# A change to a kernel

A Trainium2 kernel in Tile. Each change is traced through the code before it is run; then its result is given, and at the end why.

## The inputs

From the reference program:

~~~python
D_MODEL = 1024
BATCH = 1
SEQ = 512
DEPTH = 2
EPS = 1e-6
NEG_INF = -1e30
FORCED_SCORE = 1e9
NSA_HEADS = 8
NSA_KV_GROUPS = 2
NSA_HEAD_DIM = 64
CMP_BLOCK = 32
CMP_STRIDE = 16
CMP_HIDDEN = 256
SEL_BLOCK = 64
SEL_TOP_N = 16
WINDOW = 512
NSA_Q_BLOCK = 64
MLA_HEADS = 8
MLA_Q_RANK = 256
MLA_KV_RANK = 128
MLA_NOPE_DIM = 64
MLA_ROPE_DIM = 32
MLA_V_DIM = 64
ROPE_THETA = 10000.0
ATTN_Q_BLOCK = 128
REL_BUCKETS = 32
REL_MAX_DIST = 128
CONV_WIDTH = 3
D_FF = 2816
N_EXPERTS = 8
TOP_K = 2
D_FF_EXPERT = 1408
MOE_ROW_BLOCK = 256
NSA_Q_W = NSA_HEADS * NSA_HEAD_DIM
NSA_KV_W = NSA_KV_GROUPS * NSA_HEAD_DIM
NSA_GATE_W = NSA_HEADS * 3
EVEN_IN_SIZES = (NSA_Q_W,) + (NSA_KV_W,) * 6 + (NSA_GATE_W, MLA_Q_RANK, MLA_KV_RANK, MLA_ROPE_DIM)
EVEN_IN_W = sum(EVEN_IN_SIZES)
MIX_OUT_W = NSA_HEADS * NSA_HEAD_DIM + MLA_HEADS * MLA_V_DIM
kernel_name = 'hybrid_nsa_mla_shortconv_moe'
~~~

The reference program's inputs, by name, type and shape:

~~~text
x: float32 [1, 512, 1024]
rel_bias: float32 [32, 8]
ev_mix_norm: float32 [1, 1024]
ev_w_in: float32 [1, 1024, 1720]
nsa_q_norm: float32 [1, 64]
nsa_k_norm: float32 [1, 3, 64]
nsa_cmp_pos: float32 [1, 2, 32, 64]
nsa_cmp_w1: float32 [1, 2, 2048, 256]
nsa_cmp_w2: float32 [1, 2, 256, 64]
mla_cq_norm: float32 [1, 256]
mla_ckv_norm: float32 [1, 128]
mla_w_uq: float32 [1, 256, 768]
mla_w_ukv: float32 [1, 128, 1024]
mla_q_norm: float32 [1, 96]
mla_k_norm: float32 [1, 96]
ev_w_out: float32 [1, 1024, 1024]
ev_ffn_norm: float32 [1, 1024]
ffn_w_gate: float32 [1, 1024, 2816]
ffn_w_up: float32 [1, 1024, 2816]
ffn_w_down: float32 [1, 2816, 1024]
od_mix_norm: float32 [1, 1024]
od_w_in: float32 [1, 1024, 3072]
conv_w: float32 [1, 3, 1024]
od_w_out: float32 [1, 1024, 1024]
od_ffn_norm: float32 [1, 1024]
moe_w_router: float32 [1, 1024, 8]
moe_b_router: float32 [1, 8]
moe_w_gate: float32 [1, 8, 1024, 1408]
moe_w_up: float32 [1, 8, 1024, 1408]
moe_w_down: float32 [1, 8, 1408, 1024]
~~~

## The kernel

This version passes the check below. Parts that the changes do not touch are left out, as marked.

~~~python
import math
from contextlib import ExitStack
from itertools import count
import numpy as np
import concourse.bass as bass
import concourse.tile as tile
from concourse import mybir
from concourse.bass import ds
from concourse.masks import make_identity
from concourse._compat import with_exitstack
F32 = mybir.dt.float32
F32R = mybir.dt.float32r
# ... lines 13 to 15 left out
OP = mybir.AluOpType
AX = mybir.AxisListType
PSUM = bass.MemoryType.PSUM
DRAM = bass.MemoryType.DRAM
ET = mybir.EngineType
T = 512
D = 1024
NT = T // 128
KD = D // 128
# ... lines 25 to 27 left out
EPS = 1e-6
BIG = 1e30
FF = 2816
NF = FF // 128
E = 8
FE = 1408
NFE = FE // 128
XT = 32
AHEAD = 2
# ... lines 37 to 42 stand in the diff
CW = 2048
PW = 1024
IN_GROUPS = ((0, 512), (512, 512), (1024, 256), (1280, 440))
MOE_GROUPS = ((0, 512), (512, 512), (1024, 384))
DN_BLOCKS = ((0, 4), (4, 4), (8, 3))
def ffn_order():
    order, waiting = [], []
    for f in range(NF):
        order.append(("up", f))
        if f % 2 == 1:
            if waiting:
                order.append(("down", waiting.pop(0)))
            if f % 4 == 1:
                waiting.append((0, 2) if f == 1 else (f - 3, 4))
# ... lines 57 to 61 left out
def _pair(ws):
    return np.concatenate([_kblocks(w, w.shape[1]).reshape(128, -1) for w in ws], axis=1).reshape(-1)
def lay_out(i):
# ... lines 65 to 67 left out
    a["w_ev_in"] = np.concatenate([_kblocks(w[kb * 512:(kb + 1) * 512, c:c + n], n)
                                   for c, n in IN_GROUPS for kb in range(2)])
    w = f["nsa_cmp_w1"][0]
    a["w_cmp1"] = np.concatenate([_kblocks(w[s, kb * 1024:(kb + 1) * 1024], 256)
                                  for s in range(2) for kb in range(2)])
# ... lines 73 to 78 left out
    a["w_ev_out"] = np.concatenate([_kblocks(w[kb * 512:(kb + 1) * 512, c:c + 512], 512)
                                    for kb in range(2) for c in (0, 512)])
    w = f["od_w_out"][0]
    a["w_od_out"] = np.concatenate([_kblocks(w[kb * 512:(kb + 1) * 512, c:c + 512], 512)
                                    for c in (0, 512) for kb in range(2)])
    col = lambda w, j: w[:, j * 128:(j + 1) * 128]
    g, u = f["ffn_w_gate"][0], f["ffn_w_up"][0]
    a["w_gu"] = np.concatenate([_pair([col(g, j), col(u, j)]) for j in range(NF)])
    w = [col(f["od_w_in"][0], b * KD + j) for j in range(KD) for b in (1, 2, 0)]
    a["w_od_in"] = np.concatenate([_pair(w[j:j + 2]) for j in range(0, 3 * KD, 2)])
    w = f["ffn_w_down"][0]
    a["w_down"] = np.concatenate([_kblocks(w[r:r + 256], D) for r in range(0, FF, 256)])
    for name, src in (("w_eg", "moe_w_gate"), ("w_eu", "moe_w_up")):
        w = f[src][0]
        a[name] = np.stack([np.concatenate([_kblocks(w[e, kb * 512:(kb + 1) * 512, c:c + n], n)
                                            for c, n in MOE_GROUPS for kb in range(2)]) for e in range(E)])
# ... lines 95 to 114 left out
PP_GQ, PP_GK, PP_CQ, PP_CKV, PP_MQ, PP_MK, PP_POS, PP_CONV, PP_WR = 0, 1, 4, 6, 7, 8, 9, 41, 65
# ... lines 116 to 153 left out
class Buf:
    def __init__(self, region, shape, dtype):
        self.region, self.shape, self.dtype = region, shape, dtype
        self.log, self.tile, self.before, self.over = [], None, None, False
        self.last, region.last = region.last, self
# ... lines 159 to 179 left out
class View:
    def __init__(self, buf, part, cut):
        self.buf, self.part, self.cut = buf, part, cut
# ... lines 183 to 186 left out
class Region:
    def __init__(self, pool, tag):
        self.pool, self.tag, self.last = pool, tag, None
    def buf(self, shape, dtype=F32):
        return Buf(self, shape, dtype)
class Ring:
    def __init__(self, *regions):
        self.regions, self.n = regions, 0
# ... lines 195 to 197 left out
class Plan:
    RATE = {"PE": (0.01, 2400.0), "ACT": (0.052, 1200.0), "DVE": (0.069, 960.0), "POOL": (0.15, 476.0),
            "DMA": (0.0, 720.0)}
    WAIT = {("PE", "PE"): 0.06, ("ACT", "ACT"): 0.04, ("DVE", "DVE"): 0.13, ("POOL", "POOL"): 0.1,
            ("PE", "ACT"): 0.2, ("PE", "DVE"): 0.2, ("ACT", "PE"): 0.28, ("DVE", "PE"): 0.25,
            ("ACT", "DVE"): 0.14, ("DVE", "ACT"): 0.12, ("ACT", "POOL"): 0.16, ("DVE", "POOL"): 0.16,
            ("POOL", "ACT"): 0.07, ("POOL", "DVE"): 0.06}
    def __init__(self):
        self.ops = []
    def add(self, engine, n, issue, reads=(), writes=()):
        fixed, rate = self.RATE[engine]
        op = len(self.ops)
        deps = set()
        for bufs, write in ((reads, False), (writes, True)):
            for b in bufs:
                buf, part = b if isinstance(b, tuple) else (b, None)
                deps |= buf.touch(op, part, write)
        deps.discard(op)
        self.ops.append((engine, fixed + n / rate, issue, deps))
    def run(self):
        n = len(self.ops)
        after = [[] for _ in range(n)]
        for j, (_, _, _, deps) in enumerate(self.ops):
            for d in deps:
                after[d].append(j)
        engine = [o[0] for o in self.ops]
        wait = lambda d, j: 2.0 if engine[d] == "DMA" else self.WAIT.get((engine[d], engine[j]), 0.2)
# ... lines 225 to 228 left out
        ready = [0.0] * n
# ... lines 230 to 234 left out
        for _ in range(n):
            start, _, j = min((max(free[e], ready[j]), -rest[j], j) for e in can for j in can[e])
            e, cost, issue, _ = self.ops[j]
# ... lines 238 to 240 left out
            for a in after[j]:
                left[a] -= 1
                ready[a] = max(ready[a], free[e] + wait(j, a))
                if not left[a]:
                    can[self.ops[a][0]].add(a)
class Weights:
    def __init__(self, nc):
        self.nc = nc
# ... lines 249 to 254 stand in the diff
    def add(self, src, offset, *shapes, keep=False):
        m = sum(k * n for k, n in shapes)
        at = 0
        for k, n in shapes:
            self.add_part(src, offset, m, at, k, n, keep)
            at += k * n
        return offset + 128 * m
# ... lines 262 to 267 stand in the diff
                ap, m = self.chunks[self.loaded]
                pool, tag = slot = self.raw_free.pop(0)
# ... lines 270 to 281 stand in the diff
                m = p.k * p.n
                src = raw[:, p.at:p.at + m]
                self.nc.scalar.copy(p.t[:, 0, :m], src)
                self.nc.vector.tensor_tensor(p.t[:, 1, :m], src, p.t[:, 0, :m].bitcast(F32), op=OP.subtract)
                if p.keep:
                    p.raw, p.raw_slot = self.raw.pop(p.chunk)
                else:
                    self.raw_free.append(self.raw.pop(p.chunk)[1])
            else:
                return
    def use(self):
        while self.ready <= self.used:
            before = self.ready
            self.pump(1)
            assert self.ready > before
# ... lines 297 to 303 stand in the diff
        self.pump(0)
    def resume(self, chunks, ahead):
        self.loaded, self.ready = chunks, self.used
        self.used -= ahead
        held = [p.slot[1] for p in self.pieces[self.used:self.ready]]
        self.part_free = [s for s in self.part_free if s[1] not in held]
class Piece:
    def __init__(self, chunk, at, k, n, keep):
        self.chunk, self.at, self.k, self.n, self.keep = chunk, at, k, n, keep
    def hi(self, k, cols=slice(None)):
        return self.t[:, 0, k * self.n:(k + 1) * self.n][:, cols]
    def lo(self, k, cols=slice(None)):
# ... lines 316 to 321 stand in the diff
        for _ in range(halves):
            self.grow()
    def grow(self):
        for u, v in (("h", self.h), ("l", self.l)):
            tag = f"{self.tag}{len(v)}{u}"
            v.append(self.pool.tile([128, 4, T], F32R, name=tag, tag=tag, bufs=1))
    @classmethod
    def of(cls, h, l):
# ... lines 330 to 332 left out
    def hi(self, k, s):
        return self.h[k // 4][:, k % 4, s]
    def lo(self, k, s):
        return self.l[k // 4][:, k % 4, s]
@with_exitstack
def kernel_body(ctx: ExitStack, tc: tile.TileContext, A, out, stop=None):
    nc = tc.nc
    PE, DVE, ACT, POOL = nc.tensor, nc.vector, nc.scalar, nc.gpsimd
    ctx.enter_context(tc.manual_schedule())
    cst = ctx.enter_context(tc.tile_pool(name="cst", bufs=1))
    small = ctx.enter_context(tc.tile_pool(name="small", bufs=2))
    dram = ctx.enter_context(tc.tile_pool(name="scratch", bufs=1, space=DRAM))
    lx = ctx.enter_context(ExitStack())
    act = lx.enter_context(tc.tile_pool(name="act", bufs=1))
# ... lines 347 to 350 left out
    def bcast(row, n, off=0):
        return bass.AP(tensor=row.tensor, offset=row.offset + off, ap=[[0, 128], [1, n]])
    def load_gain(n):
        nc.sync.dma_start(gain, bcast(A["gains"], D, n * D))
# ... lines 355 to 358 left out
    POOL.memset(mhalf, -0.5)
    W = Weights(nc)
    wx = ctx.enter_context(ExitStack())
    def weight_room(name, raw, parts):
        W.room(wx.enter_context(tc.tile_pool(name=name, bufs=1, side="right")), raw, parts)
    weight_room("wa", 0, 3)
    def add_pairs(src, off, times, k, n):
        for _ in range(times):
            for half in range(2):
                W.add_part(src, off, 2 * k * n, half * k * n, k, n)
            off += 128 * 2 * k * n
    for s in MIX_ORDER:
        if s in range(4):
            c, n = IN_GROUPS[s]
            add_pairs(A["w_ev_in"], D * c, 2, 2, n)
        elif s in ("c0", "c1"):
            add_pairs(A["w_cmp1"], 128 * 4096 * int(s[1]), 2, 4, 256)
        elif s == "c2":
            W.add(A["w_cmp2"], 0, (4, DH))
        elif s in ("lq0", "lq1"):
            W.add(A["w_uq"], 128 * 768 * int(s[2]), (2, 384))
        elif s == "lkv":
            W.add(A["w_ukv"], 0, (1, 1024))
    add_pairs(A["w_ev_out"], 0, 4, 2, 512)
# ... lines 383 to 389 stand in the diff
    off = 0
    for _ in range(3 * KD // 2):
        off = W.add(A["w_od_in"], off, (KD, 128), (KD, 128))
    off = 0
    for _ in range(4):
        off = W.add(A["w_od_out"], off, (2, 512), (2, 512))
    ng, nd = D * FE, FE * D
    for e in range(E):
        off = e * ng
        for _, n in MOE_GROUPS:
            for a in ("w_eg", "w_eu"):
                W.add(A[a], off, (2, n), (2, n), keep=True)
                W.add(A[a], off + 128 * 4 * n, (2, n), (2, n), keep=True)
            off += 128 * 8 * n
        off = e * nd
        for c in range(2):
            for _, n in DN_BLOCKS:
                off = W.add(A["w_ed"], off, (2, 512), (n - 2, 512), keep=True)
    def mm3(o, lh, ll, rh, rl, start, stop):
        PE.matmul(o, lh, rh, start=start, stop=False)
        PE.matmul(o, lh, rl, start=False, stop=False)
        PE.matmul(o, ll, rh, start=False, stop=stop)
    def split(hi, lo, src):
        ACT.copy(hi, src)
        DVE.tensor_tensor(lo, src, hi.bitcast(F32), op=OP.subtract)
    def rsqrt_mean(dst, ss, n):
        p, m = ss.shape[0], ss.shape[1]
        DVE.tensor_scalar(dst, ss, 1.0 / n, EPS, op0=OP.mult, op1=OP.add)
        POOL.tensor_tensor(dst, dst, mhalf[:p, :m], op=OP.pow)
    def normer(xT, tile_of, psum, tag, kept=lambda i, xn: None):
        xs, sums, halves, factors = {}, {}, {}, {}
        left, right = slice(0, D // 2), slice(D // 2, D)
        def early(i):
            xn = xs[i] = tile_of()
            ss = halves[i] = work.tile([128, 1], F32, name="sh")
            ACT.activation(xn[:, left], x[i][:, left], AF.Square, accum_out=ss)
            DVE.tensor_scalar(ss, ss, D * EPS, None, op0=OP.add)
        def squares(i):
            ss = sums[i] = small.tile([128, 1], F32, name="ss")
# ... lines 429 to 433 left out
        def factor(i):
            rs = factors[i] = small.tile([128, 1], F32, name="rs")
            if i in halves:
                DVE.tensor_scalar(rs, sums[i], halves[i], 1.0 / D, op0=OP.add, op1=OP.mult)
                POOL.tensor_tensor(rs, rs, mhalf[:, :1], op=OP.pow)
            else:
                rsqrt_mean(rs, sums[i], D)
        def scale(i):
            for s in (left, right) if i in halves else (slice(0, D),):
# ... lines 443 to 448 left out
        def transpose(i):
            xn = xs.pop(i)
            for b in range(2):
                pt = psum.tile([128, 4, 128], F32, name="pt", tag=tag)
                for j in range(4):
                    PE.transpose(pt[:, j], xn[:, (4 * b + j) * 128:(4 * b + j + 1) * 128], ident)
                split(xT.h[b][:, :, i * 128:(i + 1) * 128], xT.l[b][:, :, i * 128:(i + 1) * 128], pt)
# ... lines 456 to 459 left out
    with ExitStack() as l0:
# ... lines 461 to 477 left out
        def halves(hi, lo, src, n, dst, reads, scale=None):
            if scale is None:
                op("ACT", n, lambda: ACT.copy(hi(), src()), reads, dst[:1])
                op("DVE", n, lambda: DVE.tensor_tensor(lo(), src(), hi().bitcast(F32), op=OP.subtract),
                   [*reads, dst[0]], dst[1:])
            else:
                op("ACT", n + 110, lambda: ACT.activation(hi(), src(), AF.Copy, scale=scale()), reads, dst[:1])
                op("DVE", n + 60, lambda: DVE.scalar_tensor_tensor(lo(), src(), scale(), hi().bitcast(F32), op0=OP.mult,
                                                              op1=OP.subtract), [*reads, dst[0]], dst[1:])
        def factors(buf, rs, ss, n, width):
            op("DVE", n, lambda: DVE.tensor_scalar(rs(), ss(), 1.0 / width, EPS, op0=OP.mult, op1=OP.add), (), [buf])
            op("POOL", 70 + 78 * n, lambda: POOL.tensor_tensor(rs(), rs(), mhalf[:rs().shape[0], :n], op=OP.pow), (), [buf])
        chunk_bufs = {}
        def take():
# ... lines 492 to 494 left out
            if p.chunk not in chunk_bufs:
                ap, size = W.chunks[p.chunk]
                raw = chunk_bufs[p.chunk] = raws.buf([128, PW])
                op("DMA", size, lambda: nc.sync.dma_start(raw()[:, :size], ap), (), [raw])
            raw = chunk_bufs[p.chunk]
# ... lines 500 to 502 left out
            src = lambda: raw()[:, p.at:p.at + m]
# ... lines 504 to 507 left out
            op("DVE", m, lambda: DVE.tensor_tensor(p.t[:, 1, :m], src(), p.t[:, 0, :m].bitcast(F32), op=OP.subtract),
               [raw], [part])
# ... lines 510 to 561 left out
            op("DVE", D + 60, lambda: DVE.scalar_tensor_tensor(xn(), x(), rs(), gb(), op0=OP.mult, op1=OP.mult),
               [x, sm, gb], [xn])
# ... lines 564 to 566 left out
                def transpose(b=b, pt=pt):
                    for j in range(4):
                        PE.transpose(pt()[:, j], xn()[:, (4 * b + j) * 128:(4 * b + j + 1) * 128], ident)
# ... lines 570 to 587 left out
        def project(gi, evac):
            n = IN_GROUPS[gi][1]
            pos = [early_u.buf([128, 512]) for _ in range(NT)]
            for kb in range(4):
                p, part = take()
                for i in range(NT):
                    def go(i=i, kb=kb, p=p):
                        s = slice(i * 128, (i + 1) * 128)
                        for k in range(2):
                            a = 2 * kb + k
                            mm3(pos[i]()[:, :n], Xh[a // 4]()[:, a % 4, s], Xl[a // 4]()[:, a % 4, s], p.hi(k), p.lo(k),
                                a == 0, a == KD - 1)
# ... lines 600 to 607 left out
            op("DVE", n * width, lambda: DVE.tensor_reduce(ss(), sq()[:, :n * width].rearrange("p (n d) -> p n d", d=width),
                                                           axis=AX.X, op=OP.add), [sq], [sm])
# ... lines 610 to 613 left out
            op("DVE", 512, lambda: DVE.tensor_tensor(qn()[:, i].rearrange("p (h d) -> p h d", d=DH),
                                                     p().rearrange("p (h d) -> p h d", d=DH),
                                                     rs()[:, :, None].to_broadcast([128, 8, DH]), op=OP.mult),
               [p, sm], [qn[i]])
# ... lines 618 to 641 left out
            op("DVE", 1, lambda: DVE.tensor_scalar(sm()[:, 1:2], sm()[:, 1:2], 2.0, None, op0=OP.mult), (), [sm])
# ... lines 643 to 647 left out
            op("DVE", 24, lambda: DVE.tensor_scalar(gates()[:, i], gates()[:, i], 1.0, None, op0=OP.add), (), [gates[i]])
# ... lines 649 to 651 left out
        op("DVE", 1, lambda: DVE.tensor_scalar(gq8, pp[:, PP_GQ:PP_GQ + 1], DH ** -0.5, None, op0=OP.mult), [consts], [gq8b])
        def transposes(reads, src, n=128, ring=early_t):
            pt = ring.buf([128, T])
            def go():
                for i in range(NT):
                    PE.transpose(pt()[:n, i * 128:(i + 1) * 128], src(i), ident)
# ... lines 658 to 665 left out
                op("DVE", 570, lambda s=s, o=o, t=t: DVE.scalar_tensor_tensor(
                    t()[o], pt()[s], gq8[s], t()[s].bitcast(F32), op0=OP.mult, op1=OP.subtract), [pt, gq8b, t[0]], [t[1]])
# ... lines 668 to 683 left out
                    op("DVE", 256, lambda g=g, hf=hf, c=c, n=n, pos=pos: DVE.tensor_tensor(
                        c()[:, :, g, :n], CT()[:, :, g, hf:], pos[:, :, None].to_broadcast([128, 8, n]), op=OP.add),
                       [CT], [c[g]])
        def compress(s):
            pb = early_t.buf([128, 512])
            p = lambda: pb()[:64, :256]
            for q in range(4):
                w, part = take_whole()
                c = CD[s][q // 2]
                def go(q=q, w=w, c=c):
                    for k in range(4):
                        PE.matmul(p(), c()[:, 4 * (q % 2) + k].rearrange("p g c -> p (g c)"), w(k),
                                  start=q == 0 and k == 0, stop=q == 3 and k == 3)
# ... lines 697 to 699 left out
            op("DVE", 256, lambda: DVE.tensor_scalar(t(), t(), 0.044715, 1.0, op0=OP.mult, op1=OP.add), (), [t])
            op("DVE", 256, lambda: DVE.tensor_tensor(t(), p(), t(), op=OP.mult), [pb], [t])
            op("ACT", 256, lambda: ACT.activation(t(), t(), AF.Tanh, scale=math.sqrt(2.0 / math.pi)), (), [t])
            op("DVE", 256, lambda: DVE.tensor_scalar(t(), t(), 1.0, 0.5, op0=OP.add, op1=OP.mult), (), [t])
            op("DVE", 256, lambda: DVE.tensor_tensor(hc()[:, s], p(), t(), op=OP.mult), [pb, t], [hc[s]])
        def compress2():
            w, part = take()
            pcs = []
            for s in range(2):
# ... lines 709 to 716 left out
                def go(s=s, h=h, pc=pc):
                    for j in range(2):
                        mm3(pc()[:64], h()[:, 0, j], h()[:, 1, j], w.hi(2 * s + j), w.lo(2 * s + j), j == 0, j == 1)
# ... lines 720 to 727 left out
            op("DVE", 128, lambda: DVE.tensor_scalar(kc(), pk()[:64][:, None, :].to_broadcast([64, 2, DH]), rs(), None,
                                                     op0=OP.mult), [pk, sm], [t])
# ... lines 730 to 747 left out
                op("POOL", 64, lambda a=a, j=j, t=t, gg=gg: POOL.tensor_tensor(rt()[:, a, j], t, gg, op=OP.mult), [consts], [rt])
# ... lines 749 to 754 left out
                    op("POOL", n, lambda j=j, half=half: POOL.tensor_tensor(v(j), src(j), tabs(2 * half + j), op=OP.mult),
                       [*reads, rt], [t[j]])
                op("POOL", n, lambda half=half, o=o: POOL.tensor_tensor(dst(half), v(0), v(1), op=o), [t], writes)
# ... lines 758 to 773 left out
        def up_q(i, c, wq, part):
            pb, t, sm = early_u.buf([128, 512]), spare.buf([128, 512]), tiny.buf([128, 32])
            p4 = lambda: pb()[:, :384].rearrange("p (h d) -> p h d", d=96)
            raw = lambda: t()[:, 384:].rearrange("p (h d) -> p h d", d=32)
            ss, rs = lambda: sm()[:, :4], lambda: sm()[:, 4:8]
            s = slice(i * 128, (i + 1) * 128)
            def go():
                for k in range(2):
                    PE.matmul(pb()[:, :384], mq[k]()[:, s], wq(k), start=k == 0, stop=k == 1)
# ... lines 783 to 786 left out
            op("DVE", 384, lambda: DVE.tensor_reduce(ss(), t()[:, :384].rearrange("p (h d) -> p h d", d=96), axis=AX.X,
                                                     op=OP.add), [t["s"]], [sm])
            factors(sm, rs, ss, 4, 96)
            op("DVE", 256, lambda: DVE.tensor_tensor(q4()[:, :, :64], p4()[:, :, :64], rs()[:, :, None].to_broadcast(
                [128, 4, 64]), op=OP.mult), [pb, sm], [qm[i, c]])
            op("DVE", 128, lambda: DVE.tensor_tensor(raw(), p4()[:, :, 64:], rs()[:, :, None].to_broadcast([128, 4, 32]),
                                                     op=OP.mult), [pb, sm], [t["r"]])
# ... lines 794 to 808 left out
            op("DVE", 256, lambda: DVE.tensor_reduce(ss(), sq(), axis=AX.X, op=OP.add), [t], [sm])
            op("DVE", 4, lambda: DVE.tensor_scalar(ss(), ss(), krss()[:, i:i + 1], None, op0=OP.add), [krss], [sm])
            factors(sm, rs, ss, 4, 96)
            op("DVE", 256, lambda: DVE.tensor_tensor(k4()[:, :, :64], k4()[:, :, :64], rs()[:, :, None].to_broadcast(
                [128, 4, 64]), op=OP.mult), [sm], [km[i, c]])
            op("POOL", 128, lambda: POOL.tensor_tensor(k4()[:, :, 64:], krr()[:, i, None, :].to_broadcast([128, 4, 32]),
                                                       rs()[:, :, None].to_broadcast([128, 4, 32]), op=OP.mult),
               [krr, sm], [km[i, c]])
# ... lines 817 to 857 left out
            op("DVE", 256, lambda: DVE.tensor_tensor(t(), pb(), CB()[:, :, 24 - 8 * i:56 - 8 * i], op=OP.add), [pb, CB], [t])
            op("DVE", 256, lambda: DVE.tensor_reduce(m8(0), t(), axis=AX.X, op=OP.max), [t], [sm])
            op("POOL", 256, lambda: POOL.tensor_tensor(t(), t(), wide(0), op=OP.subtract), [sm], [t])
# ... lines 861 to 896 left out
        lows, sums = Ring(rs_[1]), Ring(rs_[2])
# ... lines 898 to 912 left out
        def values(P, i, g, b):
            for kt in range(-1 if b == 0 else 0, i + 1):
                pt, pp_ = Tt.buf([128, 4, 128]), split_bufs.buf([128, 2, 4, 128], F32R)
                def transpose(kt=kt, pt=pt):
                    for hh in range(4):
                        src = Pc[i % 2]()[:, 4 * g + hh] if kt < 0 else P()[:, hh, kt * 128:(kt + 1) * 128]
                        PE.transpose(pt()[:, hh], src, ident)
# ... lines 920 to 944 left out
        for n in range(len(items) + AHEAD):
            if n < len(items):
                if items[n][1:] == (0, 0):
                    cmp_scores(items[n][0])
                waiting.append(scores(*items[n]))
            if n >= AHEAD:
                values(waiting.pop(0), *items[n - AHEAD])
# ... lines 952 to 959 left out
        pair, sums = [], Ring(rv[0])
        S2, F2 = Ring(*banks[:2]), Ring(banks[2])
        def head_transposes(h, a):
            src, col = ((qm, PP_MQ), (km, PP_MK))[a]
# ... lines 964 to 971 left out
        def latent_scores(h):
# ... lines 973 to 975 left out
            for i in range(NT):
# ... lines 977 to 984 left out
                else:
                    op("PE", 3 * nk, lambda s=s, nk=nk, pb=pb: mm3(pb()[:, :nk], qh()[:, s], ql()[:, s], kh()[:, :nk],
# ... lines 987 to 994 left out
                op("POOL", nk / 2, lambda c=c, prob=prob: POOL.tensor_scalar(prob(), prob(), m(1)[:, c], 1.0, op0=OP.mult,
                                                                           op1=OP.mult), [sm[i]], [P[i]])
            return P
        def latent_values(P, h):
            o = O.buf([128, T])
            rows_ = slice(64 * (h % 2), 64 * (h % 2) + 64)
            for kt in range(NT):
                s = slice(kt * 128, T)
                n = T - kt * 128
                pt = Tt.buf([128, T])
                ph, pl = (split_bufs2.buf([128, T], F32R) for _ in range(2))
                def transpose(kt=kt, pt=pt):
                    for i in range(kt, NT):
                        PE.transpose(pt()[:, i * 128:(i + 1) * 128], P()[:, i, kt * 128:(kt + 1) * 128], ident)
# ... lines 1009 to 1015 left out
            if h % 2 == 0:
                pair.append(sums.buf([128, T]))
# ... lines 1018 to 1022 left out
        for h in range(H + 2):
            if h < H:
                waiting.append(latent_scores(h))
            if h >= 2:
                latent_values(waiting.pop(0), h - 2)
        x = [r.buf([128, D]) for r in rx]
        for i in range(NT):
            op("DMA", 1024, lambda i=i: nc.sync.dma_start(x[i](), A["x"][i * 128:(i + 1) * 128]), (), [x[i]])
        for c in range(2):
            ws = [take(), take()]
            for i in range(NT):
                p = F2.buf([128, 512])
                s = slice(i * 128, (i + 1) * 128)
                for kb in range(2):
                    def go(p=p, s=s, kb=kb, w=ws[kb][0]):
                        for k in range(2):
                            mm3(p(), oh[0]()[:, 2 * kb + k, s], ol[0]()[:, 2 * kb + k, s], w.hi(k), w.lo(k),
                                kb == 0 and k == 0, kb == 1 and k == 1)
                    op("PE", 6 * 512, go, [oh[0][i, kb], ol[0][i, kb], ws[kb][1]], [p])
                xc = lambda i=i, c=c: x[i]()[:, c * 512:c * 512 + 512]
                op("DVE", 512, lambda p=p, xc=xc: DVE.tensor_tensor(xc(), p(), xc(), op=OP.add), [p], [x[i][c]])
        for _ in range(3):
            take()
        plan.run()
        x = [b() for b in x]
# ... lines 1048 to 1053 stand in the diff
    psB = ctx.enter_context(tc.tile_pool(name="psB", bufs=4, space=PSUM))
    lb = ctx.enter_context(ExitStack())
    bpool = lb.enter_context(tc.tile_pool(name="bpool", bufs=1))
    work = lb.enter_context(tc.tile_pool(name="work", bufs=1))
    row_tile = lambda: work.tile([128, D], F32, name="xn", tag="hT", bufs=6)
    def out_proj(y, blocks, mid, end, between=lambda: None):
        first, last = blocks[0], blocks[-1]
        def pair(p, kb, i, w):
            s = slice(i * 128, (i + 1) * 128)
            for k in range(2):
                mm3(p, y.hi(2 * kb + k, s), y.lo(2 * kb + k, s), w.hi(k), w.lo(k),
                    kb == first and k == 0, kb == last and k == 1)
        pos = [psA.tile([128, 512], F32, name=f"po{i}", tag="p") for i in range(NT)]
        for kb in blocks:
            w = W.use()
            for i in range(NT):
                pair(pos[i], kb, i, w)
                if kb == last:
                    DVE.tensor_tensor(x[i][:, :512], pos[i], x[i][:, :512], op=OP.add)
            W.done(w)
        between()
        ws = [W.use() for _ in blocks]
        half = len(blocks) // 2
        for i in range(NT):
            p = psB.tile([128, 512], F32, name="po", tag="g")
            for j, kb in enumerate(blocks):
                pair(p, kb, i, ws[j])
                if j == half - 1:
                    mid(i)
                if kb == last:
                    DVE.tensor_tensor(x[i][:, 512:], p, x[i][:, 512:], op=OP.add)
                    end(i)
                if i == NT - 1 and j < half:
                    W.done(ws[j], splits=0)
        W.done(*ws[half:], splits=0)
    def out_rest(y, norm, transpose):
        ws, ps = [], {}
        def part(i, n):
            if n == len(ws):
                ws.append(W.use())
            c, kb = divmod(n, 2)
            if kb == 0:
                ps[c, i] = (psA, psB)[c].tile([128, 512], F32, name="po", tag="pg"[c])
            s = slice(i * 128, (i + 1) * 128)
            for k in range(2):
                mm3(ps[c, i], y.hi(4 + 2 * kb + k, s), y.lo(4 + 2 * kb + k, s), ws[n].hi(k), ws[n].lo(k),
                    kb == 0 and k == 0, kb == 1 and k == 1)
            if kb == 1:
                cs = slice(512 * c, 512 * c + 512)
                DVE.tensor_tensor(x[i][:, cs], ps[c, i], x[i][:, cs], op=OP.add)
            if i == NT - 1:
                W.done(ws[n], splits=0)
# ... lines 1106 to 1140 left out
    xT = Act(bpool, "b")
    norm, transpose = normer(xT, row_tile, psA, "p")
# ... lines 1143 to 1148 left out
    hT = {}
    everything = slice(0, T)
    def product(p, w, s):
        for k in range(KD):
            mm3(p[:, s], w.hi(k), w.lo(k), xT.hi(k, s), xT.lo(k, s), k == 0, k == KD - 1)
    def first(n, late, finish):
        ws = []
        ps = [psB.tile([128, T], F32, name="pg", tag="g") for _ in range(n)]
        for half in range(2):
            for j in range(n):
                if half == 0:
                    ws.append(W.use())
                product(ps[j], ws[j], slice(256 * half, 256 * half + 256))
                if half == 0 and j in late:
                    late[j]()
                if half == 1:
                    W.done(ws[j])
                    if j in finish:
                        finish[j](ps)
        return ps
    def product_of_next():
        w = W.use()
        p = psB.tile([128, T], F32, name="pg", tag="g")
        product(p, w, everything)
# ... lines 1173 to 1179 stand in the diff
        split(hT[f][:, 0], hT[f][:, 1], sg)
    def ff_down(f0, nf, mid, end):
        ws = [W.use() for _ in range(nf)]
        for i in range(NT):
            s = slice(i * 128, (i + 1) * 128)
            ps = [psA.tile([128, 512], F32, name="pd", tag="p") for _ in range(2)]
            for f in range(nf):
                for c in range(2):
                    cs = slice(c * 512, c * 512 + 512)
                    mm3(ps[c], hT[f0 + f][:, 0, s], hT[f0 + f][:, 1, s], ws[f].hi(0, cs), ws[f].lo(0, cs),
                        f == 0, f == nf - 1)
                if f == nf // 2 - 1:
                    mid(i)
                if i == NT - 1 and f < nf // 2:
                    W.done(ws[f])
            for c in range(2):
                cs = slice(c * 512, c * 512 + 512)
                DVE.tensor_tensor(x[i][:, cs], ps[c], x[i][:, cs], op=OP.add)
            end(i)
# ... lines 1199 to 1206 stand in the diff
                if stop == 2:
                    ff_down(*f, nothing, dump)
                    return
                xT2 = Act(act, "a")
                norm, transpose = normer(xT2, row_tile, psA, "p")
                ff_down(*f, *handover(norm, transpose))
            else:
# ... lines 1214 to 1222 stand in the diff
    zs = [work.tile([128, T + 2], F32, name=f"z{j}") for j in range(2)]
    for z in zs:
# ... lines 1225 to 1231 stand in the diff
        w = [pp[:, PP_CONV + 3 * j + a:PP_CONV + 3 * j + a + 1] for a in range(3)]
        DVE.tensor_scalar(y, z[:, 2:], w[2], None, op0=OP.mult)
        for a in (1, 0):
            DVE.scalar_tensor_tensor(y, z[:, a:a + T], w[a], y, op0=OP.mult, op1=OP.add)
        DVE.tensor_tensor(y, pb, y, op=OP.mult)
        split(yT.hi(j, everything), yT.lo(j, everything), y)
    ready = first(4, {0: lambda: transpose(2), 2: lambda: transpose(3)}, {2: lambda ps: conv_tile(0, *ps[:3])})
    for j in range(1, KD):
        ps = [ready[3] if j == 1 else product_of_next()]
        ps += [product_of_next() for _ in range(2)]
# ... lines 1242 to 1244 left out
    nc.sync.dma_start(rest, A["rest"])
    idx = cst.tile([128, E, 2], I32, name="idx")
    pos = cst.tile([128, NT, E], F32, name="pos")
    wr = rt.tile([128, KD, 16], F32R, name="wr")
    wr32 = pp[:, PP_WR:PP_WR + 64].rearrange("p (k e) -> p k e", e=E)
    split(wr[:, :, :8], wr[:, :, 8:], wr32)
    lt = rt.tile([128, 2, 128], BF16, name="lt")
    POOL.tensor_copy(lt[:, 0], cc[:, CC_LT:CC_LT + 128])
    POOL.memset(lt[:, 1], 1.0)
    tok = rt.tile([128, NT, 2], BF16, name="tok")
    for i in range(NT):
        POOL.memset(tok[:, i, 0:1], 128.0 * i)
        POOL.tensor_copy(tok[:, i, 1:2], cc[:, CC_TOK:CC_TOK + 1])
# ... lines 1258 to 1264 left out
    DVE.tensor_tensor(low, numbers[:, None, :].to_broadcast([128, E, E]), numbers[:, :, None].to_broadcast([128, E, E]),
# ... lines 1266 to 1275 left out
    rows2 = [act.tile([128, 2, D], F32, name=f"xr{j}", tag=t, bufs=1) for j, t in enumerate(("a0h", "a0l"))]
    xr = [rows2[i // 2][:, i % 2] for i in range(NT)]
    next_row = iter(xr)
    norm, _ = normer(None, lambda: next(next_row), psA, "p", keep_row)
    xl = act.tile([128, KD, 128], F32, name="xl", tag="a1h", bufs=1)
    oh0 = act.tile([128, NT, 128], F32, name="oh0", tag="a1l", bufs=1)
    cmp = work.tile([128, 2, NT, E, E], F32, name="cmp", tag="y", bufs=2)
    split_rows = {}
    pl = psB.tile([128, NT, 16], F32, name="pl", tag="g")
    def transpose(i):
        hl = split_rows[i] = [work.tile([128, KD, 128], F32R, name="hT", tag="hT", bufs=6) for _ in range(2)]
        for b in range(2):
            pt = psA.tile([128, 4, 128], F32, name="pt", tag="p")
            for j in range(4):
                k = 4 * b + j
                PE.transpose(pt[:, j], xr[i][:, k * 128:(k + 1) * 128], ident)
            split(hl[0][:, 4 * b:4 * b + 4], hl[1][:, 4 * b:4 * b + 4], pt)
    def logits(i):
        h, l = split_rows.pop(i)
        p = psB.tile([16, 128], F32, name="plT", tag="g")
        for k in range(KD):
            if k == 0:
                PE.matmul(p, wr[:, k], h[:, k], start=True, stop=False)
# ... lines 1299 to 1305 stand in the diff
        PE.transpose(pl[:, i], lT, ident[:16, :16])
    def gained(b):
        c = slice(512 * b, 512 * b + 512)
        DVE.tensor_tensor(xr[LAST][:, c], x[LAST][:, c], gain[:, c], op=OP.mult)
    def gained_transposes(b):
        pt = psA.tile([128, 4, 128], F32, name="pt", tag="p")
        for j in range(4):
            k = 4 * b + j
            PE.transpose(pt[:, j], xr[LAST][:, k * 128:(k + 1) * 128], ident)
        ACT.copy(xl[:, 4 * b:4 * b + 4], pt)
    def gained_logits(b):
        for k in range(4 * b, 4 * b + 4):
            PE.matmul(pl[:, LAST, :8], xl[:, k], wr32[:, k], start=k == 0, stop=k == KD - 1)
    sq = work.tile([128, D], F32, name="sq", tag="hT", bufs=6)
    sl = [work.tile([128, 1], F32, name=f"sl{b}") for b in range(2)]
    rl = work.tile([128, 1], F32, name="rl")
    def last_squares(b):
        c = slice(512 * b, 512 * b + 512)
        ACT.activation(sq[:, c], x[LAST][:, c], AF.Square, accum_out=sl[b])
    def warm(n):
        p = psA.tile([128, 256], F32, name="warm", tag="p")
        for _ in range(n):
# ... lines 1328 to 1333 left out
    def mid(i):
        if i == 1:
            gained_transposes(0)
        elif i == 2:
            transpose(0)
        elif i == 3:
# ... lines 1340 to 1352 left out
    POOL.tensor_tensor(rl, rl, mhalf[:, :1], op=OP.pow)
# ... lines 1354 to 1362 left out
    DVE.tensor_tensor(lg[:, :LAST], pl[:, :LAST, :8], bias.to_broadcast([128, LAST, E]), op=OP.add)
    DVE.tensor_tensor(lg[:, :LAST], pl[:, :LAST, 8:], lg[:, :LAST], op=OP.add)
    DVE.scalar_tensor_tensor(lg[:, LAST:], pl[:, LAST:, :8], rl, bias, op0=OP.mult, op1=OP.add)
    one, other = (lg[:, :, :, None].to_broadcast([128, NT, E, E]), lg[:, :, None, :].to_broadcast([128, NT, E, E]))
# ... lines 1367 to 1450 left out
    with ExitStack() as l0:
        mo = l0.enter_context(tc.tile_pool(name="mo", bufs=1))
        rows_of = lambda e, b, n=128: bass.IndirectOffsetOnAxis(ap=idx[:n, e, b:b + 1], axis=0)
        S = {}
# ... lines 1455 to 1489 left out
        def gate_up(e, j, between=None, after=None, early=None):
# ... lines 1491 to 1497 left out
            sg = mo.tile([128, 512], F32, name="sg", bufs=2)
            ge = mo.tile([XT, 512], F32, name="ge")
            su = mo.tile([64, 512], F32, name="su")
            ws = [], []
# ... lines 1502 to 1536 left out
        def h_transposes(e, f0, nf):
            if f0 == 0:
                S["hT", e] = tuple(mo.tile([128, NFE, 128], F32R, name=f"hT{u}") for u in "hl")
# ... lines 1540 to 1566 left out
        def down(e, c, between=()):
# ... lines 1568 to 1575 left out
            ws = []
# ... lines 1577 to 1634 left out
    with tc.If(most > 128 + XT):
        with ExitStack() as l0:
            fb = l0.enter_context(tc.tile_pool(name="fb", bufs=1))
# ... lines 1638 to 1650 left out
            with tc.For_i(0, 24, 1) as j:
# ... lines 1652 to 1654 left out
                with tc.If(have > least):
# ... lines 1656 to 1672 left out
                    def chunk(src, off, nk, n):
                        raw = fb.tile([128, CW], F32, name="raw", bufs=2)
                        hi, lo = (fb.tile([128, CW], F32R, name=f"w{u}", bufs=2) for u in "hl")
# ... lines 1676 to 1681 left out
                    for c0, n in MOE_GROUPS:
# ... lines 1683 to 1692 left out
                        sg = fb.tile([128, 512], F32, name="sg")
# ... lines 1694 to 1712 left out
def kernel(**inputs):
# ... lines 1714 to 1717 left out
    A = {k: nc.dram_tensor(k, v.shape, mybir.dt.from_np(v.dtype), kind="ExternalInput").ap() for k, v in arrays.items()}
# ... lines 1719 to 1723 left out
~~~

## The check

Each version is built for the chip and then run in the instruction-level simulator with its race detector on. The run must end, and the outputs must be finite and agree with the reference within bounds. A version can fail by a data race, a semaphore race, a deadlock, NaN or inf, wrong values, a read of memory that it has not written, or a refusal by the build. The simulator fills memory that was never written with NaN and refuses most reads of bytes that still belong to an earlier tile. Tile gives a tile its slot at its first write; tiles of one tag take their slots in the order in which the code first writes them, while other ready work may be reordered; a deadlock over slots is found when the kernel is built.

## Change 1, to the kernel above

~~~diff
--- before.py
+++ after.py
@@ -37,6 +37,7 @@
 PACE = 2
 GATE_UP_PACE = (1, 3, 2, 2)
 NTINY = 8
+PLAIN = 2
 MIX_ORDER = (1, 3, 0, "latent", "t0", "lq0", "c0", "lkv", "t1", "c1", "c2", "lq1", "k0", 2, "q", "k1")
 WHOLE_HEADS = 2
 WHOLE_TILES = 8
@@ -249,6 +250,7 @@
         self.chunks, self.raw, self.pieces = [], {}, []
         self.raw_free, self.part_free = [], []
         self.loaded = self.ready = self.used = 0
+        self.groups = {}
     def room(self, pool, raw, parts):
         self.raw_free += [(pool, f"{pool.name}r{i}") for i in range(raw)]
         self.part_free += [(pool, f"{pool.name}p{i}") for i in range(parts)]
@@ -262,6 +264,13 @@
     def add_part(self, src, offset, row, at, k, n, keep=False):
         self.pieces.append(Piece(len(self.chunks), 0, k, n, keep))
         self.chunks.append((bass.AP(tensor=src.tensor, offset=src.offset + offset + at, ap=[[row, 128], [1, k * n]]), k * n))
+    def add_products(self, src, offset, scratch):
+        for m in range(2):
+            self.chunks.append((bass.AP(tensor=src.tensor, offset=src.offset + offset + m * PW,
+                                        ap=[[2 * PW, 128], [1, PW]]), PW))
+        g = self.groups[len(self.chunks) - 1] = Products(self.nc, len(self.chunks) - 2, scratch)
+        self.pieces += g.pieces
+        return offset + 128 * 2 * PW
     def pump(self, pieces=99):
         while True:
             if self.loaded < len(self.chunks) and self.raw_free:
@@ -270,12 +279,19 @@
                 t = pool.tile([128, PW], F32, name=tag, tag=tag, bufs=1)
                 self.nc.sync.dma_start(t[:, :m], ap)
                 self.raw[self.loaded] = t, slot
+                if self.loaded in self.groups:
+                    self.groups[self.loaded].sums(*(self.raw[self.loaded - 1 + m][0] for m in range(2)))
                 self.loaded += 1
             elif (pieces and self.ready < len(self.pieces) and self.pieces[self.ready].chunk in self.raw
-                  and self.part_free):
+                  and (self.part_free or getattr(self.pieces[self.ready], "j", 0) % 2)):
                 pieces -= 1
                 p = self.pieces[self.ready]
                 self.ready += 1
+                if isinstance(p, Operand):
+                    slot = None if p.j % 2 else self.part_free.pop(0)
+                    for chunk in p.group.split(p, slot):
+                        self.raw_free.append(self.raw.pop(chunk)[1])
+                    continue
                 raw, raw_slot = self.raw[p.chunk]
                 pool, tag = p.slot = self.part_free.pop(0)
                 p.t = pool.tile([128, 2, PW], F32R, name=tag, tag=tag, bufs=1)
@@ -297,7 +313,7 @@
         self.used += 1
         return self.pieces[self.used - 1]
     def done(self, *pieces, splits=99):
-        self.part_free += [p.slot for p in pieces]
+        self.part_free += [p.slot for p in pieces if p.slot]
         self.pump(splits)
     def let_go(self, *pieces):
         self.raw_free += [p.raw_slot for p in pieces]
@@ -316,6 +332,39 @@
         return self.t[:, 1, k * self.n:(k + 1) * self.n][:, cols]
     def whole(self, k):
         return self.raw[:, k * self.n:(k + 1) * self.n]
+class Operand:
+    def __init__(self, group, j, chunk):
+        self.group, self.j, self.chunk, self.slot = group, j, chunk, None
+    def hi(self, k):
+        return self.t[:, 0, k * 128:(k + 1) * 128]
+    def lo(self, k):
+        return self.t[:, 1, k * 128:(k + 1) * 128]
+class Products:
+    def __init__(self, nc, chunk, scratch):
+        self.nc, self.chunk, self.scratch = nc, chunk, scratch
+        self.pieces = [Operand(self, j, chunk + 1) for j in range(7)]
+    def sums(self, a, b):
+        h = PW // 2
+        s3, s2 = self.scratch()
+        add = self.nc.gpsimd.tensor_tensor
+        add(s3, a[:, :h], b[:, :h], op=OP.subtract)
+        add(b[:, :h], b[:, :h], b[:, h:], op=OP.add)
+        add(s2, b[:, :h], a[:, :h], op=OP.subtract)
+        self.s2 = s2
+        self.src = [a[:, :h], a[:, h:], s2, s3, b[:, :h], a[:, h:], b[:, h:]]
+    def split(self, p, slot):
+        h, j, nc = PW // 2, p.j, self.nc
+        if slot:
+            pool, tag = self.slot = slot
+            self.t = pool.tile([128, 2, PW], F32R, name=tag, tag=tag, bufs=1)
+        if j % 2 or j == 6:
+            p.slot = self.slot
+        p.t = self.t[:, :, h * (j % 2):h * (j % 2) + h]
+        nc.scalar.copy(p.t[:, 0], self.src[j])
+        nc.vector.tensor_tensor(p.t[:, 1], self.src[j], p.t[:, 0].bitcast(F32), op=OP.subtract)
+        if j == 1:
+            nc.gpsimd.tensor_tensor(self.src[5], self.src[1], self.s2, op=OP.subtract)
+        return {5: [self.chunk], 6: [self.chunk + 1]}.get(j, [])
 class Act:
     def __init__(self, pool, tag, halves=2):
         self.pool, self.tag, self.h, self.l = pool, tag, [], []
@@ -383,7 +432,10 @@
     og = od = 0
     for do, f in FFN_ORDER:
         if do == "up":
-            og = W.add(A["w_gu"], og, (KD, 128), (KD, 128))
+            if f < PLAIN:
+                og = W.add(A["w_gu"], og, (KD, 128), (KD, 128))
+            else:
+                og = W.add_products(A["w_gu"], og, lambda f=f: scratch(f))
         else:
             for _ in range(0, f[1], 2):
                 od = W.add(A["w_down"], od, (1, D), (1, D))
@@ -1048,6 +1100,7 @@
         gain = gb()
         oT = Act.of([b() for b in oh], [b() for b in ol])
         W.resume(len(chunk_bufs), 3)
+    scratch = lambda f: [work.tile([128, PW // 2], F32, name="sum", tag=t, bufs=n) for t, n in (("y", 2), (f"z{f % 2}", 1))]
     weight_room("wb", 6, 3)
     rt = wx.enter_context(tc.tile_pool(name="rt", bufs=1, side="right"))
     psA = ctx.enter_context(tc.tile_pool(name="psA", bufs=4, space=PSUM))
@@ -1173,7 +1226,7 @@
         W.done(w)
         return p
     def ff_tile(f, pg, pu):
-        sg = work.tile([128, T], F32, name="sg", bufs=2)
+        sg = work.tile([128, T], F32, name="sg", tag="R", bufs=2)
         hT[f] = work.tile([128, 2, T], F32R, name="hT", tag="hT", bufs=6)
         ACT.activation(sg, pg, AF.Silu)
         DVE.tensor_tensor(sg, pu, sg, op=OP.mult)
@@ -1199,8 +1252,74 @@
         W.done(*ws[nf // 2:], splits=0)
         for f in range(nf):
             del hT[f0 + f]
+    sums = [act.tile([128, 2, 4, T // 2], F32R, name=f"t{j + 1}", tag=t, bufs=1)
+            for j, t in enumerate(("a0h", "a0l", "a1h", "a1l"))]
+    tok2 = [slice(0, T // 2), slice(T // 2, T)]
+    class Half:
+        def __init__(self, kb, s):
+            self.hi = lambda k: xT.hi(4 * kb + k, tok2[s])
+            self.lo = lambda k: xT.lo(4 * kb + k, tok2[s])
+    class Sum:
+        def __init__(self, j):
+            self.hi = lambda k: sums[j - 1][:, 0, k]
+            self.lo = lambda k: sums[j - 1][:, 1, k]
+    as32 = lambda j, part: sums[j - 1][:, part].bitcast(F32)
+    whole = {(0, 0): as32(3, 0), (0, 1): as32(3, 1), (1, 0): as32(4, 1), (1, 1): as32(4, 0)}
+    def unsplit(s):
+        for kb in range(2):
+            POOL.tensor_tensor(whole[kb, s], xT.h[kb][:, :, tok2[s]].bitcast(F32), xT.l[kb][:, :, tok2[s]].bitcast(F32),
+                               op=OP.add)
+    def right_sums():
+        for dst, a, b in ((as32(1, 1), whole[0, 1], whole[0, 0]), (as32(2, 1), whole[1, 1], as32(1, 1)),
+                          (as32(3, 1), whole[1, 1], whole[0, 1]), (as32(4, 1), whole[1, 0], as32(2, 1))):
+            DVE.tensor_tensor(dst, a, b, op=OP.subtract)
+        for j in (2, 3, 1, 4):
+            ACT.copy(sums[j - 1][:, 0], as32(j, 1))
+            DVE.tensor_tensor(sums[j - 1][:, 1], as32(j, 1), as32(j, 0), op=OP.subtract)
+    RIGHT = [Half(0, 0), Half(1, 0), Sum(2), Sum(3), Sum(1), Half(1, 1), Sum(4)]
+    def ff_products(f):
+        two = [128, 2, T // 2]
+        c, a, b, d = (psB.tile(two, F32, name="pg", tag="g") for _ in range(4))
+        place = [c[:, 0], a[:, 0], a[:, 1], b[:, 0], b[:, 1], d[:, 0], d[:, 1]]
+        r = work.tile([128, 5, T // 2], F32, name="R", bufs=2)
+        ws = []
+        def go(j):
+            while len(ws) <= j:
+                ws.append(W.use())
+            for k in range(4):
+                mm3(place[j], ws[j].hi(k), ws[j].lo(k), RIGHT[j].hi(k), RIGHT[j].lo(k), k == 0, k == 3)
+        def add(dst, x, y):
+            DVE.tensor_tensor(dst, x, y, op=OP.add)
+        go(0)
+        ACT.copy(r[:, 4], c[:, 0])
+        go(1)
+        W.done(ws[0], ws[1])
+        late = f == PLAIN
+        if late:
+            go(5)
+        go(2)
+        add(r[:, 0:4:2], a, r[:, 4:5].to_broadcast(two))
+        go(3)
+        W.done(ws[2], ws[3])
+        go(4)
+        add(r[:, 3:5], b, r[:, 2:3].to_broadcast(two))
+        if not late:
+            go(5)
+        add(r[:, 1], d[:, 0], r[:, 4])
+        ACT.activation(r[:, 0:2], r[:, 0:2], AF.Silu)
+        add(r[:, 4], b[:, 1], r[:, 3])
+        W.done(ws[4], ws[5])
+        go(6)
+        add(r[:, 3], d[:, 1], r[:, 3])
+        hT[f] = work.tile([128, 2, T], F32R, name="hT", tag="hT", bufs=6)
+        h = r[:, 0:2]
+        DVE.tensor_tensor(h, r[:, 3:5], h, op=OP.mult)
+        two_of = lambda j: hT[f][:, j].rearrange("p (a t) -> p a t", a=2)
+        split(two_of(0), two_of(1), h)
+        W.done(ws[6])
     nothing = lambda i: None
-    late = {0: lambda: transpose(2), 1: lambda: transpose(3)}
+    unsplit(0)
+    late = {0: lambda: transpose(2), 1: lambda: transpose(3), 2: lambda: unsplit(1)}
     for n, (do, f) in enumerate(FFN_ORDER):
         if do == "down":
             if n == len(FFN_ORDER) - 1:
@@ -1214,9 +1333,10 @@
                 ff_down(*f, nothing, nothing)
         elif f == 0:
             first(4, late, {1: lambda ps: ff_tile(0, *ps[:2]), 3: lambda ps: ff_tile(1, *ps[2:])})
-        elif f > 1:
-            pg = product_of_next()
-            ff_tile(f, pg, product_of_next())
+        elif f >= PLAIN:
+            if f == PLAIN:
+                right_sums()
+            ff_products(f)
     load_gain(3)
     xT = xT2
     yT = Act(bpool, "b")
@@ -1225,7 +1345,7 @@
         POOL.memset(z[:, :2], 0.0)
     def conv_tile(j, pc, pu, pb):
         z = zs[j % 2]
-        ct = work.tile([128, T], F32, name="sg", bufs=2)
+        ct = work.tile([128, T], F32, name="ct", tag="R", bufs=2)
         ACT.copy(ct, pc)
         DVE.tensor_tensor(z[:, 2:], pu, ct, op=OP.mult)
         y = work.tile([128, T], F32, name="y", bufs=2)
@@ -1299,7 +1419,7 @@
             PE.matmul(p[:8], wr[:, k, :8], l[:, k], start=False, stop=False)
             if k:
                 PE.matmul(p, wr[:, k], h[:, k], start=False, stop=k == KD - 1)
-        lT = work.tile([16, 128], F32, name="sg", bufs=2)
+        lT = work.tile([16, 128], F32, name="lT", tag="R", bufs=2)
         ACT.copy(lT, p)
         return lT
     def back(i, lT):
~~~

### Trace

1. Hunks in order.
 - `PLAIN = 2` and `self.groups`: tiles 0 and 1 keep the old path.
 - `add_products`: two chunks of `PW` per tile, seven `Operand` pieces.
 - `pump`: calls `sums` when a group's second chunk is loaded; operand branch, with odd `j` exempt from `part_free`.
 - `done`: skips a piece whose slot is None.
 - `Operand`, `Products`: POOL sums in raw tiles and in `scratch`; splits into part slots.
 - FFN weight list: `add_products` for `f >= 2`.
 - `scratch`: work tags `y` (2 slots), `z0` and `z1` (1 each).
 - `sg`, `ct`, `lT` move to tag `R`, 2 slots.
 - `sums`, `unsplit`, `right_sums`, `ff_products`: act tags a0h, a0l, a1h, a1l; four psB banks; `R`.
 - FFN loop calls `right_sums` once, then `ff_products`.

2. Is the algebra right? With g = [A11 A12] and u = [A21 A22], `src` is A11, A12, S2, S3, S1, S4, A22. Here S3 = A11-A21, S1 = A21+A22 (in place in `b[:, :h]`, after S3 read it), S2 = S1-A11, S4 = A12-S2. `RIGHT` is B11, B21, T2, T3, T1, B22, T4, with T1 = B12-B11, T2 = B22-T1, T3 = B22-B12, T4 = B21-T2. In `r`: r0 = P2+P1, r2 = P6+P1, r3 = P7+r2, r4 = P5+r2, r1 = P3+r4, then r4 = P5+r3 and r3 = P4+r3. That gives g in r0, r1 and u in r3, r4, the Winograd form with T4's sign turned. Correct.

3. Does `right_sums` overwrite a half too early? T3 goes into `as32(3, 1)`, which holds B12, after T1 read it; T4 goes into `as32(4, 1)`, holding B21, in place. The copies then overwrite `as32(3, 0)` (B11) and `as32(4, 0)` (B22), whose last reads were in the four subtractions. Closed by that order.

4. Are the tokens of `unsplit` written? `unsplit(0)` reads 0..255, the columns that `product(ps[j], ws[j], slice(0, 256))` reads before `late[0]` runs. `unsplit(1)` runs at j = 2, after `transpose(2)` and `transpose(3)` at 0 and 1. Closed.

5. PSUM: each of c, a, b, d is 2 x 256 x 4 = 2048 B, one bank; psB has four. `a[:, 1]` starts after `a[:, 0]` stopped, so its start flag clears bits and keeps data, as the Trainium skill's PSUM page states. For `d`, the read of `d[:, 0]` against the write of `d[:, 1]` is a same-bank pair inside one tile, which Tile serializes. No DVE add has two PSUM inputs. POOL touches SBUF only.

6. Part slots: `wa` gives 3 and `wb` 3, six in all. A group takes four (j = 0, 2, 4, 6); the even pieces 0, 2, 4 have no slot and the odd ones return it, so each slot is returned once. `late` holds at most pieces 2 to 5, two slots. No shortage.

7. Raw slots and `scratch`: how many groups can be loaded before the first is split? `weight_room("wb", 6, 3)` gives six raw slots; a group holds two until `{5: [self.chunk], 6: [self.chunk + 1]}`. `ffn_order` gives up0, up1, up2, up3, down(0,2), up4, up5, up6, up7, down(2,4). The down at (0,2) is one `W.add` of two shapes, thus two chunks d0, d1.

8. Run it. Raw holds 2a 2b 3a 3b d0 d1. Splitting j = 5 and 6 of tile 2 frees two slots and 4a, 4b load; `sums` of 4 takes a second-round `y` and `z0`, whose former readers (j = 1, 2, 3 of tile 2) are already written. Tile 3 likewise lets 5a, 5b load; `sums` of 5 takes `y` and `z1`. Splitting d0 frees a slot and 6a loads. Splitting d1 frees another; the loop returns to `if self.loaded < len(self.chunks) and self.raw_free`, tested before any split, and 6b loads. `self.groups[self.loaded].sums(...)` of tile 6 is therefore written before piece j = 0 of tile 4.

9. What does that ask for? `scratch(6)` wants a third `y` and `z0` (6 % 2 = 0). Tile 4's S3 sits in one of the two `y` slots, to be read at its j = 3; tile 4's S2 sits in the only `z0`, to be read at j = 2 and by `nc.gpsimd.tensor_tensor(self.src[5], self.src[1], self.s2, ...)` after j = 1. All of these are later in the code.

10. Can it resolve? For its `y` slot, the S3 write for tile 6 waits only for ACT and DVE work. The S2 write, `add(s2, b[:, :h], a[:, :h])` on POOL, needs tile 4's `z0` released, which needs the S4 subtraction, also on POOL and written later. The Trainium skill's PSUM page calls GpSimd's queue strict FIFO. With the code's order kept, as `tc.manual_schedule()` and the kernel's own `Plan` indicate, POOL waits for an instruction behind itself. Even the earlier S3 write stands ahead of that S4 on POOL, and piece j = 5 and the rest of tile 4 wait for S4. Only a scheduler that moved S4 ahead of the blocked write would escape; no printed line asks for that.

11. Does something hold tile 6 back? `pump` tests only `raw_free`; nothing counts `y` or `z` slots, unlike raw and part tags, which are handed out only after their last reader is written. Lines 57 to 61 could only flush the order's tail; more raw slots elsewhere would load groups sooner.

12. Remaining: `R` grows to 5 x 256 x 4 = 5120 B in two slots, 6 KiB more than `sg`; the total cannot be formed. `sums` tiles are 8192 B, the size of the act tiles, and `xT2` takes those tags only after the last `ff_products`.

13. Forecast: the arithmetic, PSUM use and part slots hold. The first fault to be met is the cycle at tile 6 over `z0` on POOL, expected as a deadlock found at the build. The doubt left is whether Tile would reorder the POOL work around it.

Verdict before the run: it deadlocks (chance of passing: 27 in 100).

### Result

The version deadlocked.

~~~text
DeadlockException: Deadlock detected!
Tile wbr5_4172 (needed by I-4173, InstDMACopy from kernel.py::280) is waiting for a slot of tag 'wbr5' (without tag= or offset=, a tile's tag is its name) of pool 'wb' (bufs=1); all of that tag's slots are held by wbr5_3822.
Tile sum_4069 (needed by I-4072, InstTensorTensor from kernel.py::352) is waiting for a slot of tag 'z0' of pool 'work' (bufs=1); all of that tag's slots are held by sum_3854.
Tile pd_4233 (needed by I-4235, InstMatmult from kernel.py::461) is waiting for a slot of tag 'p' of pool 'psA' (bufs=4); all of that tag's slots are held by pd_4201, pd_4202, pd_4217, pd_4218.
If the tiles on a line above must be live at the same time, raise bufs= for their tag or give some of them another tag.
  line 1840, in kernel: with tile.TileContext(nc) as tc:
~~~

## Trying a fix

Steps 8 to 10 found it. `sum_4069`, wanted by I-4072 for tag `z0`, is tile 6's S2; its holder `sum_3854` is tile 4's, whose S4 subtraction stands behind I-4072 on POOL. The waits for `wbr5` and `p` follow. Loading must also count live scratch pairs.

~~~diff
--- before.py
+++ after.py
@@ -252,4 +252,5 @@
         self.loaded = self.ready = self.used = 0
         self.groups = {}
+        self.live = 0
     def room(self, pool, raw, parts):
         self.raw_free += [(pool, f"{pool.name}r{i}") for i in range(raw)]
@@ -274,5 +275,6 @@
     def pump(self, pieces=99):
         while True:
-            if self.loaded < len(self.chunks) and self.raw_free:
+            if (self.loaded < len(self.chunks) and self.raw_free
+                    and (self.loaded not in self.groups or self.live < 2)):
                 ap, m = self.chunks[self.loaded]
                 pool, tag = slot = self.raw_free.pop(0)
@@ -282,4 +284,5 @@
                 if self.loaded in self.groups:
                     self.groups[self.loaded].sums(*(self.raw[self.loaded - 1 + m][0] for m in range(2)))
+                    self.live += 1
                 self.loaded += 1
             elif (pieces and self.ready < len(self.pieces) and self.pieces[self.ready].chunk in self.raw
@@ -292,4 +295,6 @@
                     for chunk in p.group.split(p, slot):
                         self.raw_free.append(self.raw.pop(chunk)[1])
+                    if p.j == 3:
+                        self.live -= 1
                     continue
                 raw, raw_slot = self.raw[p.chunk]
~~~

Tile 6's second chunk now waits until piece 3 of tile 4 is written, after every reader of tile 4's S2 and S3. The pieces that open the gate lie in chunks already loaded, so `use` still advances. No tile is added. The new risk is a later load order; the larger hidden risk is the accuracy of the Winograd sums, not yet reached by a run. A pass is more likely than not. Chance of passing: 80 in 100.

The patched version was refused by the build.

~~~text
DOES NOT COMPILE: [INTERNAL_ERROR] [NCC_INLA001] Unhandled exception with message: === BIR verification failed ===
Reason: Instruction output is consumed by FP32r matmult I-3990 but is not rounded to FP32r
Instruction: I-3930
Opcode: TensorTensor
Instruction Source: (TensorTensor: I-3930)Source Kernel "kernel:"File "kernel.py",line 1280
Output index: 0
Argument AP:
Access Pattern: [[2048,128],[1,1024]]
Offset: 1024
Memory Location: {t2_3647}@SB<0,50464>(128x8192)#Internal DebugInfo: <t2_3647||[128, 2, 4, 256]>
[cut]
~~~

### A second try, on top of the first

The deadlock is gone; the build's refusal is a second fault that it hid. Only the start of its report is shown. I-3930 is a TensorTensor writing 1024 elements at offset 1024 of `t2_3647`: T2's subtraction into `as32(2, 1)`, an unrounded F32 write into an F32R tile. The later lo subtraction overwrites those bytes, yet the verifier still ties the write to matmul I-3990. The other three differences and `unsplit` write unrounded values into `sums` likewise. These values need F32 tiles of their own. Rounding them would lose the lo halves. Tag `hT` offers six slots of 4096 bytes, the size of one half; at the peak the four halves stand beside `hT[0]` and `hT[1]`. Each difference can replace a half no longer needed, in the order T1, T3, T2, T4.

~~~diff
--- before.py
+++ after.py
@@ -1269,6 +1269,6 @@
             self.hi = lambda k: sums[j - 1][:, 0, k]
             self.lo = lambda k: sums[j - 1][:, 1, k]
-    as32 = lambda j, part: sums[j - 1][:, part].bitcast(F32)
-    whole = {(0, 0): as32(3, 0), (0, 1): as32(3, 1), (1, 0): as32(4, 1), (1, 1): as32(4, 0)}
+    whole = {(kb, s): work.tile([128, 4, T // 2], F32, name=f"b{kb}{s}", tag="hT", bufs=6)
+             for s in range(2) for kb in range(2)}
     def unsplit(s):
         for kb in range(2):
@@ -1276,10 +1276,10 @@
                                op=OP.add)
     def right_sums():
-        for dst, a, b in ((as32(1, 1), whole[0, 1], whole[0, 0]), (as32(2, 1), whole[1, 1], as32(1, 1)),
-                          (as32(3, 1), whole[1, 1], whole[0, 1]), (as32(4, 1), whole[1, 0], as32(2, 1))):
+        t1, t2, t3, t4 = whole[0, 0], whole[1, 1], whole[0, 1], whole[1, 0]
+        for dst, a, b in ((t1, t3, t1), (t3, t2, t3), (t2, t2, t1), (t4, t4, t2)):
             DVE.tensor_tensor(dst, a, b, op=OP.subtract)
         for j in (2, 3, 1, 4):
-            ACT.copy(sums[j - 1][:, 0], as32(j, 1))
-            DVE.tensor_tensor(sums[j - 1][:, 1], as32(j, 1), as32(j, 0), op=OP.subtract)
+            t = (t1, t2, t3, t4)[j - 1]
+            split(sums[j - 1][:, 0], sums[j - 1][:, 1], t)
     RIGHT = [Half(0, 0), Half(1, 0), Sum(2), Sum(3), Sum(1), Half(1, 1), Sum(4)]
     def ff_products(f):
~~~

Every write into `sums` is now the rounded hi or lo of `split`, as for `hT`. The in-place order keeps each half until its last reader. No bytes are added. Tag `hT` is the new risk: rows 2 and 3 leave it before `unsplit(1)`, the halves before `hT[2]`, so six slots suffice if no left-out line holds another. Accuracy of the seven products has still not been seen in a run. Chance of passing: 80 in 100.

The patched version passed the check.

The run passed, so the slot cycle and the refused writes are gone for the check; the patched version was not run on a chip. Both faults are cured. The first try's gate holds back the load of a group's second chunk and of every chunk behind it, giving up some prefetch. The first cause's "tile 6's S2" and "tile 4's" rest on `ffn_order`, whose end is left out.

## Why change 1 failed

The rule stands under "The check": Tile gives a tile its slot at its first write; with the code's order kept by `tc.manual_schedule()`, a first write whose slot is released only by work written later on the same engine can never go ahead. Before the change the loader handed out a raw or part slot through a free list only after its last reader was written; the scratch tags bypass those lists.

The build's rule for the second fault: a TensorTensor whose output an FP32r matmul consumes has to round it to FP32r. The refusal shows the build applying it to bytes that are later overwritten, so unrounded intermediates belong in separate F32 tiles.

On a chip. The build stops while the instructions are being ordered, so no program exists and nothing reaches a chip.

The trace in hindsight. Steps 7 to 10 decided the deadlock: two groups of one parity out, a single slot of `z0`, no count. The message confirms the tag but prints no tile number, so tile 6 against tile 4 in step 8 stays a reconstruction from `ffn_order`, whose end is left out, and six raw slots. Step 10's queue order was an inference from `tc.manual_schedule()`; the result settles that reordering did not resolve the wait.

The first try's gate removed that wait, and the build then refused a write which the trace had examined only for order. Step 3 showed that every half is read before it is overwritten; it did not ask whether unrounded values may be stored in F32R tiles at all. The trace named no second fault.

Recounted, one bank of 2 x 256 x 4 = 2048 B holds, and so do four part slots per group against six. `R` takes 10240 B in two slots against 4096 for `sg`, 6144 B more; step 12 left that total open, and the patched version was built with it.

To carry over. When a loader is changed to issue work into scratch tags as soon as data arrives, count how many such groups can be in flight before the last reader of the first is written, and compare with the slots of each tag, not only with the loader's own free lists. A shortfall becomes a deadlock where the release needs work that stands behind the blocked write, as S4 did on POOL; otherwise the write only waits. When an F32R matmul operand tile doubles as scratch through `bitcast(F32)`, check every write into it for rounding, also those overwritten before the matmul.
